# A change to a kernel

A Trainium2 kernel in Tile. Each change is traced through the code before it is run; then its result is given, and at the end why.

## The inputs

From the reference program:

~~~python
D_MODEL = 1024
BATCH = 1
SEQ = 512
DEPTH = 2
GROUP_WIDTH = D_MODEL // 4
MIX_WIDTH = 4 * GROUP_WIDTH
FOX_HEADS = 4
FOX_HEAD_DIM = GROUP_WIDTH // FOX_HEADS
Q_BLOCK = 128
GLA_HEADS = 4
GLA_DV = GROUP_WIDTH // GLA_HEADS
GLA_DK = GLA_DV // 2
GLA_GATE_RANK = 16
GLA_GATE_TAU = 16.0
GLA_CHUNK = 64
MLA_HEADS = 4
MLA_NOPE_DIM = 64
MLA_ROPE_DIM = 32
MLA_V_DIM = GROUP_WIDTH // MLA_HEADS
MLA_Q_LORA = 256
MLA_KV_LORA = 128
ROPE_THETA = 10000.0
SSM_D_INNER = GROUP_WIDTH
SSM_HEAD_DIM = 64
SSM_HEADS = SSM_D_INNER // SSM_HEAD_DIM
SSM_GROUPS = 2
SSM_STATE = 128
SSM_CONV = 4
SSM_CHUNK = 128
SSM_CONV_DIM = SSM_D_INNER + 2 * SSM_GROUPS * SSM_STATE
FFN_HIDDEN = -(-8 * D_MODEL // (3 * 256)) * 256
EPS = 1e-6
IN_COLS = sum(IN_SPLITS)
kernel_name = "hybrid_fox_gla_mla_ssd_block"
~~~

The reference program's inputs, by name, type and shape:

~~~text
x: float32 [1, 512, 1024]
positions: int32 [1, 512]
norm1: float32 [2, 1024]
w_in: float32 [2, 1024, 3000]
fox_f_bias: float32 [2, 4]
gla_gate_w2: float32 [2, 16, 128]
gla_gate_b: float32 [2, 128]
gla_out_norm: float32 [2, 64]
mla_q_norm: float32 [2, 256]
mla_w_uq: float32 [2, 256, 384]
mla_kv_norm: float32 [2, 128]
mla_w_ukv: float32 [2, 128, 512]
ssm_conv_w: float32 [2, 4, 768]
ssm_conv_b: float32 [2, 768]
ssm_dt_bias: float32 [2, 4]
ssm_A_log: float32 [2, 4]
ssm_D: float32 [2, 4]
ssm_norm: float32 [2, 256]
w_out: float32 [2, 1024, 1024]
norm2: float32 [2, 1024]
w_gate: float32 [2, 1024, 2816]
w_up: float32 [2, 1024, 2816]
w_down: float32 [2, 2816, 1024]
final_norm: float32 [1024]
~~~

## The kernel

This version passes the check below. Parts that the changes do not touch are left out, as marked.

~~~python
import numpy as np
import concourse.bass as bass
import concourse.tile as tile
from concourse import mybir
AF = mybir.ActivationFunctionType
ALU = mybir.AluOpType
F32 = mybir.dt.float32
F32R = mybir.dt.float32r
I32 = mybir.dt.int32
PSUM = bass.MemoryType.PSUM
P = 128
T = 512
NB = T // P
D = 1024
KC = D // P
HID = 2816
HC = HID // P
EPS = 1e-6
FQ, FK, FV, FF = 0, 256, 512, 768
GQ, GK, GV, GR, GG = 772, 900, 1028, 1284, 1540
MCQ, MCKV, MKR = 1556, 1812, 1940
SZ, SXBC, SDT = 1972, 2228, 2996
NEG = -1.0e30
TAU = 16.0
AHEAD = 2
# ... lines 26 to 32 stand in the diff
    return False
def _rope_inv():
    return np.float32(10000.0) ** (-(np.arange(16, dtype=np.float32) / np.float32(16.0)))
def _consts():
    c = np.zeros((P, 2), np.float32)
    d = np.arange(P) % 32
    c[:, 0] = _rope_inv()[d % 16]
    c[:, 1] = np.where(d < 16, -1.0, 1.0)
    return c
# ... lines 42 to 50 left out
def trunk(tc, I, out, depth=2, dbg=None):
    nc = tc.nc
    PE, V, S, G = nc.tensor, nc.vector, nc.scalar, nc.gpsimd
    def blk(i, n=P):
        return slice(i * n, (i + 1) * n)
    from contextlib import ExitStack
    with ExitStack() as es:
        pool = lambda name, bufs=1, **k: es.enter_context(tc.tile_pool(name=name, bufs=bufs, **k))
        cp = pool("const")
        xp = pool("resid")
        ap = pool("act", bufs=8)
        wp = pool("weights", bufs=3)
        sp = pool("small", bufs=1)
        mp = pool("mix", bufs=1)
        pj = pool("psum_proj", bufs=2, space=PSUM)
        pm = pool("psum_mix", bufs=4, space=PSUM)
        pa = pool("psum_acc", bufs=2, space=PSUM)
        def ps_proj(name):
            return pj.tile([P, T], F32, tag="pj", name=name)
        def ps_mix(name):
# ... lines 71 to 78 stand in the diff
        ident = cp.tile([P, P], F32, name="ident")
        G.affine_select(ident, ones, pattern=[[-1, P]], compare_op=ALU.is_equal, fill=0.0, base=0,
                        channel_multiplier=1)
# ... lines 82 to 88 stand in the diff
                        channel_multiplier=-1)
        maskA = cp.tile([P, T], F32, name="maskA")
        V.memset(maskA, 0.0)
        G.affine_select(maskA[:, 384:512], zeros, pattern=[[-1, P]], compare_op=ALU.is_ge, fill=-NEG, base=0,
                        channel_multiplier=1)
        ones_h = cp.tile([P, P], F32, name="ones_h")
# ... lines 95 to 108 stand in the diff
        sel = cp.tile([40, 4, P], F32R, name="sel")
        for h in range(4):
            V.tensor_tensor(sel[:, h, :], ident[0:40, 4 + h:5 + h].broadcast_to((40, P)),
                            ident[0:40, 36 + h:37 + h].broadcast_to((40, P)), op=ALU.add)
        S.preload_act_table_set(ACT_SET)
        xb = []
# ... lines 115 to 124 stand in the diff
        nc.scalar.dma_start(prow[32:80, :], I["ssm_conv_w"].rearrange("l t (k p) -> (l t k) p", p=P))
        nc.scalar.dma_start(prow[80:92, :], I["ssm_conv_b"].rearrange("l (k p) -> (l k) p", p=P))
        nc.scalar.dma_start(prow[92:94, :], I["gla_gate_b"])
        nc.scalar.dma_start(prow[94:98, :], I["mla_q_norm"].rearrange("l (k p) -> (l k) p", p=P))
        nc.scalar.dma_start(prow[98:100, :], I["mla_kv_norm"])
        nc.scalar.dma_start(prow[100:104, :], I["ssm_norm"].rearrange("l (k p) -> (l k) p", p=P))
        nc.scalar.dma_start(prow[104:112, :], I["final_norm"].rearrange("(k p) -> k p", p=P))
        for half in range(2):
            nc.scalar.dma_start(prow[112:114, blk(half, 64)], I["gla_out_norm"])
# ... lines 134 to 142 stand in the diff
        pps = ps_mix("pps")
        PE.transpose(pps[:, 0:P], prow, ident)
        pc = cp.tile([P, P], F32, name="pc")
        V.tensor_copy(pc, pps[:, 0:P])
        col = lambda i: pc[:, i:i + 1]
        dcol = cp.tile([P, 2, 2], F32, name="dcol")
        for c in range(2):
            for hh in range(2):
                V.tensor_copy(dcol[blk(hh, 64), :, c:c + 1],
                              bc[blk(hh, 64), :, 12 + 2 * c + hh:13 + 2 * c + hh])
        gsgn = cp.tile([P, 8], F32, name="gsgn")
        V.memset(gsgn[:, 0:4], -1.0)
        V.memset(gsgn[:, 4:8], 1.0)
        gbias = cp.tile([P, 2, 8], F32, name="gbias")
        gfac = cp.tile([P, 2, 8], F32, name="gfac")
        V.tensor_tensor(gbias, bc[:, :, 0:8], gsgn.unsqueeze(1).broadcast_to((P, 2, 8)), op=ALU.mult)
        V.memset(gfac, -1.0)
        S.activation(gfac[:, :, 4:8], bc[:, :, 8:12], AF.Exp)
# ... lines 161 to 167 stand in the diff
            V.tensor_scalar(kk, kk, -12582912.0, None, op0=ALU.add)
            for c in _pieces():
                V.scalar_tensor_tensor(ang, kk, -c, ang, op0=ALU.mult, op1=ALU.add)
            pi = float(np.nextafter(np.float32(np.pi), np.float32(0)))
            V.tensor_scalar(ang, ang, pi, -pi, op0=ALU.min, op1=ALU.max)
            V.scalar_tensor_tensor(ab, ang, -1.0, ang, op0=ALU.mult, op1=ALU.max)
            V.tensor_scalar(ab, ab, -1.0, float(np.pi / 2), op0=ALU.mult, op1=ALU.add)
            S.activation(cs[64:96], ab[64:96], AF.Sin)
            S.activation(cs[96:128], ang[96:128], AF.Sin)
            V.tensor_scalar(cs[96:128], cs[96:128], rc[96:128, 1:2], None, op0=ALU.mult)
            V.memset(cs[0:64], 1.0)
        class Weights:
            def __init__(self):
                self.queue, self.ready, self.n = [], [], 0
            def add(self, load, nk, ncol, pack=None):
                self.queue.append((load, nk, ncol, pack))
            def fetch(self):
# ... lines 185 to 187 left out
                raw = wp.tile([P, 1024], F32, tag="wr", name=f"wr{i}")
                load(raw[:, :n].rearrange("p (k c) -> p k c", k=nk), raw)
                h = wp.tile([P, 1024], F32R, tag="wh", name=f"wh{i}")
                lo = wp.tile([P, 1024], F32R, tag="wl", name=f"wl{i}")
                if pack is None:
                    S.copy(h[:, :n], raw[:, :n])
                    E = G if on_pool(i) else V
                    E.tensor_tensor(lo[:, :n], raw[:, :n], h.bitcast(F32)[:, :n], op=ALU.subtract)
                else:
                    for dst, src in pack:
                        S.copy(dst(h), src(raw))
                        V.tensor_tensor(dst(lo), src(raw), dst(h.bitcast(F32)), op=ALU.subtract)
                    nk, ncol = pack_shape[nk, ncol]
                    n = nk * ncol
                self.ready.append(tuple(t[:, :n].rearrange("p (k c) -> p k c", k=nk) for t in (h, lo)))
# ... lines 203 to 208 left out
        def add_block(*srcs):
# ... lines 210 to 216 left out
            W.add(load, nk, srcs[0].shape[1])
        def add_small(l):
            def load(v, raw):
                G.memset(raw, 0.0)
                w = I["w_in"][l].rearrange("(k p) c -> p k c", p=P)
# ... lines 222 to 224 left out
            W.add(load, KC, P)
        def add_mla(l):
            v8 = lambda t, n: t[:, :8 * n].rearrange("p (k c) -> p k c", k=8)
            cut = lambda a, n, w: (lambda t: v8(t, w)[:, :, a:a + n])
            W.add(lambda v, raw: nc.sync.dma_start(v, I["mla_w_uq"][l].rearrange("(k p) c -> p k c", p=P)), 2, 384,
# ... lines 230 to 232 left out
            W.add(lambda v, raw: nc.sync.dma_start(raw[:, :512], I["mla_w_ukv"][l]), 1, 512,
                  [(dst(i), src(i)) for i in range(2)])
        def layer_weights(l):
            win, wout = I["w_in"][l], I["w_out"][l]
            cols = lambda c0: add_block(win[:, c0:c0 + P])
            add_small(l)
            for c0 in FRONT_COLS + (GQ, GK):
                cols(c0)
            tok = lambda c0: (add_block(win[0:512, c0:c0 + 256]), add_block(win[512:1024, c0:c0 + 256]))
            tok(GV)
            for c0 in (MCKV, MCQ, MCQ + P, FK, FQ):
                cols(c0)
            tok(FV)
            cols(FK + P)
            cols(FQ + P)
# ... lines 248 to 253 left out
            for j0, j1 in HID_PARTS:
                for j in range(j0, j1):
                    add_block(I["w_gate"][l][:, blk(j)])
                    add_block(I["w_up"][l][:, blk(j)])
                for m in range(KC):
                    add_block(I["w_down"][l, j0 * P:j1 * P, blk(m)])
        for l in range(depth):
            layer_weights(l)
        def prod(ps, w, act, c0=0):
            wh, wl = w
            n = len(act)
            for k, (ah, al) in enumerate(act):
                PE.matmul(ps, lhsT=wh[:, k, c0:c0 + P], rhs=ah, start=k == 0, stop=False)
                PE.matmul(ps, lhsT=wl[:, k, c0:c0 + P], rhs=ah, start=False, stop=False)
                PE.matmul(ps, lhsT=wh[:, k, c0:c0 + P], rhs=al, start=False, stop=k == n - 1)
        def prod_tok(ps, parts, b):
            n = len(parts)
            for k, ((ah, al), wh, wl) in enumerate(parts):
# ... lines 272 to 280 stand in the diff
            S.activation(t, r, AF.Square)
            V.scalar_tensor_tensor(v, t, -0.5, v, op0=ALU.mult, op1=ALU.mult)
            V.scalar_tensor_tensor(r, v, 1.5, r, op0=ALU.add, op1=ALU.mult)
            return r
        class Norm:
            def __init__(self, g0, name, final=False):
                self.g0, self.name, self.final, self.act = g0, name, final, []
            def chunk(self, k):
                name, g = self.name, col(self.g0 + k)
                ah = ap.tile([P, T], F32 if self.final else F32R, tag="ah", name=f"{name}h{k}")
                S.activation(ah, xT[k], AF.Copy, scale=g)
                if not self.final:
                    al = ap.tile([P, T], F32R, tag="al", name=f"{name}l{k}")
                    V.scalar_tensor_tensor(al, xT[k], g, ah.bitcast(F32), op0=ALU.mult, op1=ALU.subtract)
                    ah = (ah, al)
                self.act.append(ah)
                if k == 0:
# ... lines 298 to 311 stand in the diff
                PE.matmul(pr[:, b:b + 1], lhsT=r[0:1, blk(b)], rhs=onec[0:1], start=True, stop=True)
            c = sp.tile([P, 4], F32, tag="rcol", name=name)
# ... lines 314 to 320 stand in the diff
            S.copy(h, src)
            V.tensor_tensor(lo, src, h.bitcast(F32), op=ALU.subtract)
            return h, lo
        def joint_gates(l, sm, res):
            ps = ps_mix(f"jg{l}")
            for b in range(NB):
                PE.transpose(ps[:, 8 * b:8 * b + 8], sm[0:8, blk(b)], ident[0:8, 0:8])
            j = lambda nm: sp.tile([P, 4, 8], F32, tag=f"j{nm}", name=f"j{nm}{l}")
            f2 = lambda t: t.rearrange("p b c -> p (b c)")
            bcast = lambda t: t.unsqueeze(1).broadcast_to((P, 4, 8))
            y, e, s, s2, p, spl, a, csum, tot = (j(n) for n in ("y", "e", "s", "q", "p", "sp", "a", "cs", "tot"))
            V.tensor_tensor(y, ps[:, 0:32].rearrange("p (b c) -> p b c", b=4), bcast(gsgn), op=ALU.mult)
            V.tensor_tensor(y, y, bcast(gbias[:, l, :]), op=ALU.add)
            V.scalar_tensor_tensor(e, y, -1.0, y, op0=ALU.mult, op1=ALU.max)
            S.activation(e, e, AF.Exp, scale=-1.0)
            V.tensor_scalar(s, e, 2.0, None, op0=ALU.add)
# ... lines 337 to 340 left out
            for k in range(7, 0, -1):
                V.scalar_tensor_tensor(p, p, 2.0 / (2 * k + 1), s2, op0=ALU.add, op1=ALU.mult)
            V.scalar_tensor_tensor(p, p, 2.0, s, op0=ALU.add, op1=ALU.mult)
            V.scalar_tensor_tensor(spl, y, 0.0, p, op0=ALU.max, op1=ALU.add)
# ... lines 345 to 347 left out
            PE.matmul(pc_[:, 0:32], lhsT=tri, rhs=f2(a), start=True, stop=True)
            PE.matmul(pc_[:, 32:64], lhsT=ones, rhs=f2(a), start=True, stop=True)
            V.tensor_copy(f2(csum), pc_[:, 0:32])
            V.tensor_copy(f2(tot), pc_[:, 32:64])
            pre = sp.tile([P, 3, 4], F32, tag="jpre", name=f"jpre{l}")
            V.tensor_copy(pre[:, 0, :], tot[:, 0, 0:4])
            for b in (1, 2):
                V.tensor_tensor(pre[:, b, :], pre[:, b - 1, :], tot[:, b, 0:4], op=ALU.add)
            V.tensor_tensor(csum[:, 1:4, 0:4], csum[:, 1:4, 0:4], pre, op=ALU.add)
            yield
            pr = ps_mix(f"jr{l}")
            for b in range(NB):
                PE.transpose(pr[0:8, blk(b)], csum[:, b, :], ident)
            rows = sm[0:8]
            S.copy(rows, pr[0:8, :])
            rr = sp.tile([40, T], F32R, tag="jrr", name=f"jrr{l}")
# ... lines 364 to 366 left out
            ncs = sp.tile([P, 4, 4], F32, tag="jn", name=f"jn{l}")
            V.tensor_scalar(ncs, csum[:, :, 4:8], -1.0, None, op0=ALU.mult)
            dec = sp.tile([P, 4, 4], F32, tag="jd", name=f"jd{l}")
            V.tensor_tensor(dec, ncs, tot[:, :, 4:8], op=ALU.add)
            res.update(rows=rows, rr=rr, spl=spl, ncs=ncs, dec=dec, tot=tot)
        def ssm(l, fr, g_, res):
            rr, spl, ncs, dec, tot = (g_[n] for n in ("rr", "spl", "ncs", "dec", "tot"))
            z, xs, Bm, Cm = fr[0:2], fr[2:4], fr[4:6], fr[6:8]
            S.activation(dec, dec, AF.Exp)
# ... lines 376 to 382 stand in the diff
                for b in (b0, b0 + 1):
                    for c in range(2):
                        PE.transpose(ps[:, blk(2 * (b - b0) + c)], xs[c][:, blk(b)], ident)
                v4 = lambda t: t.rearrange("p (b h d) -> p b h d", b=2, h=4)
                bc4 = lambda t: t.unsqueeze(3).broadcast_to((P, 2, 4, 64))
                V.tensor_tensor(v4(xdt[b0 // 2]), v4(ps), bc4(spl[:, b0:b0 + 2, 4:8]), op=ALU.mult)
                V.tensor_tensor(v4(xdc[b0 // 2]), v4(ps), bc4(dec[:, b0:b0 + 2, :]), op=ALU.mult)
            yield
            for g in range(2):
                ps = ps_mix(f"bt{l}_{g}")
                for b in range(3):
                    PE.transpose(ps[:, blk(b)], Bm[g][:, blk(b)], ident)
                S.copy(bt[g][:, 0:384], ps[:, 0:384])
            yield
            sv = [st[0][:, 0:256], st[0][:, 256:512], st[1][:, 0:256]]
            for b in range(3):
                ps = ps_mix(f"st{l}_{b}")
                for g in range(2):
                    PE.matmul(ps[:, blk(g)], lhsT=bt[g][:, blk(b)], rhs=xdc[b // 2][:, blk(2 * (b % 2) + g)], start=True,
                              stop=True)
                if b == 0:
                    V.tensor_copy(sv[0], ps[:, 0:256])
                else:
                    for h in range(4):
                        V.scalar_tensor_tensor(sv[b][:, blk(h, 64)], sv[b - 1][:, blk(h, 64)], etot[:, b, h:h + 1],
                                               ps[:, blk(h, 64)], op0=ALU.mult, op1=ALU.add)
            yield
            for g in range(2):
                sc = ps_mix(f"sc{l}_{g}")
                for b in range(NB):
# ... lines 413 to 428 stand in the diff
                    for b in range(NB):
                        S.activation(w[:, b, :], w[:, b, :], AF.Exp, bias=ncs[:, b, h:h + 1])
                    V.tensor_tensor(wf, wf, scs, op=ALU.mult)
                    yield
                    ys = y[blk(hh, 64), :]
                    for b in range(NB):
                        PE.matmul(ys[:, blk(b)], lhsT=xdt[b // 2][:, blk(4 * (b % 2) + h, 64)], rhs=w[:, b, :],
                                  start=False, stop=False, skip_group_check=True)
                        if b:
                            PE.matmul(ys[:, blk(b)], lhsT=sv[b - 1][:, blk(h, 64)], rhs=ce[:, blk(b - 1)],
                                      start=False, stop=True, skip_group_check=True)
# ... lines 440 to 476 stand in the diff
            G.tensor_tensor(eq, eq, q, op=ALU.mult)
            yield
# ... lines 479 to 497 stand in the diff
                for t, src, ed, half in ((qs, q, eqd, second), (ks, k, ekd, first)):
                    G.memset(t, 0.0)
                    V.tensor_tensor(half(t, 0), half(src, a), half(e32, a), op=ALU.mult)
                    V.tensor_tensor(first(t, 32), first(src, a), first(ed, a), op=ALU.mult)
                    V.tensor_tensor(second(t, 64), second(src, a), second(ed, a), op=ALU.mult)
                return qs, ks
            st = [None]
# ... lines 505 to 518 stand in the diff
            for pr in range(2):
                o = ps_acc(f"go{l}_{pr}")
                V.memset(o, 0.0)
                for hh in range(2):
                    h = 2 * pr + hh
                    qs, ks = roles(h)
                    pt = ps_mix(f"ga{l}_{h}")
                    for c in range(8):
# ... lines 527 to 552 stand in the diff
                res.append(t)
        def attention(l, nm, kd, qh, kh, v, res):
            def front(h, qb):
# ... lines 556 to 562 stand in the diff
                S.activation(s[:, :n], s[:, :n], AF.Exp, scale=-1.0, bias=mx[:, 0:1], accum_out=mx[:, 1:2])
                V.reciprocal(mx[:, 1:2], mx[:, 1:2])
                V.tensor_scalar(s[:, :n], s[:, :n], mx[:, 1:2], None, op0=ALU.mult)
                return s
            def back(h, qb, s, o):
                n, u = (qb + 1) * P, f"{nm}{l}_{h}_{qb}"
# ... lines 569 to 575 stand in the diff
                              rhs=t[:, blk(kb)], start=False, stop=kb == qb, skip_group_check=True)
            blocks = [(h, qb) for h in range(4) for qb in range(NB)]
            o, held = None, []
            for i in range(len(blocks) + LOOKAHEAD):
                if i < len(blocks):
                    held.append(front(*blocks[i]))
                if i >= LOOKAHEAD:
                    h, qb = blocks[i - LOOKAHEAD]
                    if (h % 2, qb) == (0, 0):
                        o = ps_acc(f"{nm}o{l}_{h // 2}")
                        V.memset(o, 0.0)
                    back(h, qb, held.pop(0), o)
                    if (h % 2, qb) == (1, NB - 1):
                        res.append(mix_operand(o, f"{nm}{l}_{h // 2}"))
                yield
        def latents(l, cq, ckv, res):
# ... lines 592 to 610 stand in the diff
                res[nm] = parts
                yield
        class Runner:
            def __init__(self):
                self.act = []
            def start(self, gen, rate=1):
                self.act.append((gen, rate))
            def step(self):
                for item in list(self.act):
                    for _ in range(item[1]):
                        if next(item[0], self) is self:
# ... lines 622 to 627 left out
        xT = [xp.tile([P, T], F32, name=f"xT{k}") for k in range(KC)]
        norm = Norm(0, "n1_0")
        for k in range(KC):
            ps = ps_proj(f"xt_{k}")
            for b in range(NB):
                PE.transpose(ps[:, blk(b)], xb[b][k // 4][:, blk(k % 4)], ident)
# ... lines 634 to 638 left out
        for l in range(depth):
            act, r = norm.finish()
            ps = ps_proj(f"sm{l}")
            prod(ps, W.get(), act)
            sm = sp.tile([P, T], F32, tag="sm", name=f"sm{l}")
            V.tensor_tensor(sm, ps, r, op=ALU.mult)
            gates = {}
            R.start(joint_gates(l, sm, gates))
            R.step()
            rcol = token_column(r, f"rcol{l}")
            rg, fr = [], []
# ... lines 650 to 666 stand in the diff
                    rope_tables()
                R.step()
            with tc.issue_after(silu.ins):
                S.preload_act_table_set(ACT_SET)
            mix_a = {"s": [], "g": []}
            Gl = []
# ... lines 673 to 687 stand in the diff
                    ps = ps_proj(f"{tag}p{l}_{b}")[:, 0:256]
                    prod_tok(ps, parts, b)
                    S.activation(v[b // 2][:, blk(b % 2, 256)], ps, AF.Copy, scale=rcol[:, b:b + 1])
# ... lines 691 to 702 stand in the diff
            rows = gates["rows"]
            fqh, fkh = [], []
            mix_f, mix_m = [], []
            for c in range(2):
                for dst, nm, scale, one, row in ((fkh, "fkh", 1.0, -1.0, 64), (fqh, "fqh", -0.125, 1.0, 65)):
                    ps = ps_proj(f"{nm}p{l}_{c}")
# ... lines 709 to 715 stand in the diff
                        nc.gpsimd.dma_start(t[row:row + 1], rows[h:h + 1])
                        dst.append(t)
                    R.step()
                if c == 0:
                    fv = tokens("fv")
                    R.start(attention(l, "f", 66, fqh, fkh, fv, mix_f), RATE_F)
            R.drain(g_lat)
            wq = W.get()
            mqh = []
# ... lines 725 to 744 stand in the diff
                V.tensor_tensor(mkh[0][64:96], x[64:96], x2[64:96], op=ALU.add)
# ... lines 746 to 752 stand in the diff
                S.copy(mv[b // 2][:, blk(b % 2, 256)], ps)
            R.step()
            g_m = attention(l, "m", P, mqh, mkh, mv, mix_m)
            R.start(g_m, RATE_M)
            norm = Norm(16 + l * 8, f"n2_{l}")
            ops = [mix_operand(t, f"mo{l}_{i}") for i, t in enumerate(mix_a["s"] + mix_a["g"])]
            for i in range(4):
                w = W.get()
                for c in range(2):
# ... lines 762 to 764 left out
                    V.tensor_tensor(xT[m], xT[m], ps, op=ALU.add)
                    R.step()
            for nm, ops in (("f", mix_f), ("m", mix_m)):
                if nm == "m":
                    R.drain(g_m)
                for i in range(2):
                    w = W.get()
                    for c in range(4):
                        m = 4 * i + c
                        ps = ps_proj(f"o{nm}{l}_{m}")
                        prod(ps, w, ops, c0=c * P)
                        V.tensor_tensor(xT[m], xT[m], ps, op=ALU.add)
                        R.step()
                        if nm == "m":
                            norm.chunk(m)
            act, r = norm.finish()
            last_layer = l == depth - 1
            norm = Norm(104, "nf", final=True) if last_layer else Norm((l + 1) * 8, f"n1_{l + 1}")
            for j0, j1 in HID_PARTS:
                us = []
# ... lines 785 to 799 stand in the diff
                if j1 == HC:
                    with tc.issue_after(silu.ins):
                        S.preload_act_table_set(ACT_SET)
                for m in range(KC):
                    ps = ps_proj(f"d{l}_{j0}_{m}")
                    prod(ps, W.get(), us)
                    V.tensor_tensor(xT[m], xT[m], ps, op=ALU.add)
                    if j1 == HC:
                        norm.chunk(m)
        xg, r = norm.finish()
        rcol = token_column(r, "frcol")
        for b in range(NB):
            for half in range(2):
# ... lines 813 to 819 stand in the diff
                    S.activation(o, ps, AF.Copy, scale=rcol[:, b:b + 1])
                nc.sync.dma_start(out[0, blk(b), half * 512:half * 512 + 512], o)
_INS = ["x", "positions", "norm1", "w_in", "fox_f_bias", "gla_gate_w2", "gla_gate_b", "gla_out_norm",
        "mla_q_norm", "mla_w_uq", "mla_kv_norm", "mla_w_ukv", "ssm_conv_w", "ssm_conv_b", "ssm_dt_bias",
        "ssm_A_log", "ssm_D", "ssm_norm", "w_out", "norm2", "w_gate", "w_up", "w_down", "final_norm"]
def kernel(**inputs):
    import concourse.bacc as bacc
    from concourse.bass_utils import run_bass_kernel_spmd
# ... lines 828 to 830 left out
    I = {}
    for n in _INS + ["rope_const"]:
        a = arrays[f"in_{n}_dram"]
        I[n] = nc.dram_tensor(f"in_{n}_dram", a.shape, mybir.dt.from_np(a.dtype), kind="ExternalInput").ap()
    out = nc.dram_tensor("out_0_dram", (1, T, D), F32, kind="ExternalOutput").ap()
    with tile.TileContext(nc) as tc:
        trunk(tc, I, out)
    r = run_bass_kernel_spmd(nc, [arrays], core_ids=[0])
    return r.results[0]["out_0_dram"]
~~~

## The check

Each version is built for the chip and then run in the instruction-level simulator with its race detector on. The run must end, and the outputs must be finite and agree with the reference within bounds. A version can fail by a data race, a semaphore race, a deadlock, NaN or inf, wrong values, a read of memory that it has not written, or a refusal by the build. The simulator fills memory that was never written with NaN and refuses most reads of bytes that still belong to an earlier tile. Tile gives a tile its slot at its first write; tiles of one tag take their slots in the order in which the code first writes them, while other ready work may be reordered; a deadlock over slots is found when the kernel is built.

## Change 1, to the kernel above

~~~diff
--- before.py
+++ after.py
@@ -26,7 +26,7 @@
 LOOKAHEAD = 2
 RATE_F, RATE_M = 2, 2
 FRONT_COLS = (GR, GR + 128, SZ, SZ + 128) + tuple(SXBC + 128 * j for j in range(6))
-N_X = 48
+RINGS = dict(a=8, b=8, l=8, m=4, gv=2, fv=2, gg=1, gq=1, as_=3, at=2, g=5, f=6)
 ACT_SET = "natural_log_exp_and_others"
 HID_PARTS = ((0, 8), (8, 15), (15, 22))
 def on_pool(i):
@@ -71,8 +71,8 @@
             return pm.tile([P, T], F32, tag="pm", name=name)
         def ps_acc(name):
             return pa.tile([P, T], F32, tag="pa", name=name)
-        def tmp(name, cols=T, dt=F32, parts=P):
-            return mp.tile([parts, cols], dt, tag="x", bufs=N_X, name=name)
+        def tmp(tag, name, cols=T, dt=F32, parts=P):
+            return mp.tile([parts, cols], dt, tag=tag, bufs=RINGS[tag], name=name)
         ones = cp.tile([P, P], F32, name="ones")
         V.memset(ones, 1.0)
         onec = ones[:, 0:1]
@@ -82,7 +82,7 @@
         tri = cp.tile([P, P], F32, name="tri")
         G.affine_select(tri, ones, pattern=[[1, P]], compare_op=ALU.is_ge, fill=0.0, base=0,
                         channel_multiplier=-1)
-        zeros = tmp("zeros", P)
+        zeros = tmp("f", "zeros", P)
         V.memset(zeros, 0.0)
         maskT = cp.tile([P, P], F32, name="maskT")
         G.affine_select(maskT, zeros, pattern=[[1, P]], compare_op=ALU.is_ge, fill=NEG, base=0,
@@ -95,14 +95,9 @@
         V.memset(ones_h, 0.0)
         V.memset(ones_h[0:64, 0:64], 1.0)
         V.memset(ones_h[64:128, 64:128], 1.0)
-        bdiag = cp.tile([P, P], F32, name="bdiag")
-        V.memset(bdiag, 0.0)
-        for h in range(4):
-            V.memset(bdiag[32 * h:32 * h + 32, blk(h % 2, 64)], 1.0)
-        gmask = cp.tile([P, 4, 64], I32, name="gmask")
+        gmask = cp.tile([P, 64], I32, name="gmask")
         for half in range(2):
-            V.tensor_copy(gmask[64 * half:64 * half + 64],
-                          tri[64 * half:64 * half + 64, 64 * half:64 * half + 64].unsqueeze(1).broadcast_to((64, 4, 64)))
+            V.tensor_copy(gmask[blk(half, 64)], tri[blk(half, 64), blk(half, 64)])
         restart = cp.tile([P, 8, 64], F32, name="restart")
         V.memset(restart, 1.0)
         V.memset(restart[:, :, 0:1], 0.0)
@@ -115,10 +110,10 @@
         for b in range(NB):
             xb.append([])
             for half in range(2):
-                t = tmp(f"x_{b}_{half}")
+                t = tmp("a", f"x_{b}_{half}")
                 nc.sync.dma_start(t, I["x"][0, blk(b), blk(half, T)])
                 xb[b].append(t)
-        prow = tmp("prow", P)
+        prow = tmp("f", "prow", P)
         V.memset(prow, 0.0)
         for src, r0, n in (("norm1", 0, 16), ("norm2", 16, 16)):
             nc.scalar.dma_start(prow[r0:r0 + n, :], I[src].rearrange("l (k p) -> (l k) p", p=P))
@@ -134,9 +129,7 @@
         bc = cp.tile([P, 2, 16], F32, name="bc")
         for i, nm in enumerate(("fox_f_bias", "ssm_dt_bias", "ssm_A_log", "ssm_D")):
             nc.gpsimd.dma_start(bc[:, :, 4 * i:4 * i + 4], I[nm].unsqueeze(0).broadcast_to((P, 2, 4)))
-        w2 = cp.tile([48, 2, P], F32, name="w2")
-        nc.gpsimd.dma_start(w2[32:48], I["gla_gate_w2"].rearrange("l r c -> r l c"))
-        posi = tmp("posi", T, I32)
+        posi = tmp("g", "posi", T, I32)
         nc.gpsimd.dma_start(posi, I["positions"].broadcast_to((P, T)))
         rc = cp.tile([P, 2], F32, name="rc")
         nc.gpsimd.dma_start(rc, I["rope_const"])
@@ -161,7 +154,7 @@
         V.tensor_scalar(gfac[:, :, 4:8], gfac[:, :, 4:8], -1.0, None, op0=ALU.mult)
         cs = cp.tile([P, T], F32, name="cs")
         def rope_tables():
-            ang, kk, ab = tmp("ang"), tmp("kk"), tmp("ab")
+            ang, kk, ab = tmp("g", "ang"), tmp("g", "kk"), tmp("g", "ab")
             V.tensor_copy(ang, posi)
             V.tensor_scalar(ang, ang, rc[:, 0:1], None, op0=ALU.mult)
             V.tensor_scalar(kk, ang, float(1.0 / (2.0 * np.pi)), 12582912.0, op0=ALU.mult, op1=ALU.add)
@@ -272,9 +265,9 @@
                 PE.matmul(ps, lhsT=ah[:, blk(b)], rhs=wh, start=k == 0, stop=False)
                 PE.matmul(ps, lhsT=ah[:, blk(b)], rhs=wl, start=False, stop=False)
                 PE.matmul(ps, lhsT=al[:, blk(b)], rhs=wh, start=False, stop=k == n - 1)
-        def rsqrt(ps, n, name, r=None):
-            v, t = tmp(f"{name}v"), tmp(f"{name}t")
-            r = tmp(f"{name}r") if r is None else r
+        def rsqrt(ps, n, tag, name, r=None):
+            v, t = tmp(tag, f"{name}v"), tmp(tag, f"{name}t")
+            r = tmp(tag, f"{name}r") if r is None else r
             V.tensor_scalar(v, ps, 1.0 / n, EPS, op0=ALU.mult, op1=ALU.add)
             S.activation(t, v, AF.Ln)
             S.activation(r, t, AF.Exp, scale=-0.5)
@@ -298,14 +291,14 @@
                     self.acc = sp.tile([P, T], F32, tag="nacc", name=f"{name}acc")
                     S.activation(self.acc, xT[k], AF.Square)
                 else:
-                    sq = tmp(f"{name}q{k}")
+                    sq = tmp("f", f"{name}q{k}")
                     S.activation(sq, xT[k], AF.Square)
                     G.tensor_tensor(self.acc, self.acc, sq, op=ALU.add)
             def finish(self):
                 ps = ps_mix(f"{self.name}ms")
                 PE.matmul(ps, lhsT=ones, rhs=self.acc, start=True, stop=True)
                 r = sp.tile([P, T], F32, tag="rn", name=f"{self.name}r")
-                return self.act, rsqrt(ps, D, self.name, r)
+                return self.act, rsqrt(ps, D, "f", self.name, r)
         def token_column(r, name):
             pr = ps_mix(f"{name}p")
             for b in range(NB):
@@ -314,7 +307,7 @@
             V.tensor_copy(c, pr[:, 0:4])
             return c
         def mix_tile(name):
-            return tmp(f"{name}mix")
+            return tmp("m", f"{name}mix")
         def mix_operand(src, name):
             h = ap.tile([P, T], F32R, tag="ah", name=f"{name}mh")
             lo = ap.tile([P, T], F32R, tag="al", name=f"{name}ml")
@@ -376,7 +369,7 @@
             V.tensor_tensor(dec, dec, spl[:, :, 4:8], op=ALU.mult)
             etot = sp.tile([P, 4, 4], F32, tag="jet", name=f"jet{l}")
             S.activation(etot, tot[:, :, 4:8], AF.Exp)
-            lt = lambda nm: tmp(f"{nm}{l}")
+            lt = lambda nm: tmp("l", f"{nm}{l}")
             xdt, xdc, bt, st = ([lt(f"{nm}{i}") for i in range(2)] for nm in ("xdt", "xdc", "bt", "st"))
             for b0 in (0, 2):
                 ps = ps_mix(f"xt{l}_{b0}")
@@ -413,16 +406,16 @@
                     PE.matmul(sc[:, blk(b)], lhsT=Bm[g][:, blk(b)], rhs=Cm[g][:, blk(b)], start=True, stop=True)
                 y = ps_acc(f"y{l}_{g}")
                 V.memset(y, 0.0)
-                scs = tmp(f"scs{l}_{g}")
+                scs = tmp("as_", f"scs{l}_{g}")
                 S.copy(scs, sc)
                 for hh in range(2):
                     h = 2 * g + hh
                     pb = ps_mix(f"pb{l}_{h}")
                     PE.matmul(pb, lhsT=sel[:, h, :], rhs=rr, start=True, stop=True)
-                    ce = tmp(f"ce{l}_{h}", 384)
+                    ce = tmp("as_", f"ce{l}_{h}", 384)
                     S.activation(ce, pb[:, P:T], AF.Exp)
                     G.tensor_tensor(ce, ce, Cm[g][:, P:T], op=ALU.mult)
-                    wf = tmp(f"sw{l}_{h}")
+                    wf = tmp("as_", f"sw{l}_{h}")
                     w = wf.rearrange("p (b l) -> p b l", b=4)
                     V.tensor_tensor(w, pb.rearrange("p (b l) -> p b l", b=4),
                                     maskT.unsqueeze(1).broadcast_to((P, 4, P)), op=ALU.add)
@@ -440,37 +433,39 @@
                 t = mix_tile(f"ssm{l}_{g}")
                 V.scalar_tensor_tensor(t, xs[g], dcol[:, l, g:g + 1], y, op0=ALU.mult, op1=ALU.add)
                 G.tensor_tensor(t, t, z[g], op=ALU.mult)
-                q = tmp(f"sq{l}_{g}")
+                q = tmp("as_", f"sq{l}_{g}")
                 S.activation(q, t, AF.Square)
                 yield
                 pn = ps_mix(f"sn{l}_{g}")
                 PE.matmul(pn, lhsT=ones, rhs=q, start=True, stop=True)
-                rn = rsqrt(pn, P, f"sn{l}_{g}")
+                rn = rsqrt(pn, P, "as_", f"sn{l}_{g}")
                 V.scalar_tensor_tensor(t, t, col(100 + 2 * l + g), rn, op0=ALU.mult, op1=ALU.mult)
                 res.append(t)
         def gla_gate(l, sm, res):
+            w2 = sp.tile([48, P], F32, tag="w2", name=f"w2{l}")
+            nc.gpsimd.dma_start(w2[32:48], I["gla_gate_w2"][l])
             pg = ps_mix(f"gg{l}")
-            PE.matmul(pg, lhsT=w2[32:48, l, :], rhs=sm[32:48, :], start=True, stop=True)
+            PE.matmul(pg, lhsT=w2[32:48], rhs=sm[32:48, :], start=True, stop=True)
             b2 = col(92 + l)
-            mn, e = tmp(f"gmn{l}"), tmp(f"ge{l}")
+            mn, e = tmp("g", f"gmn{l}"), tmp("g", f"ge{l}")
             V.tensor_scalar(mn, pg, b2, 0.0, op0=ALU.add, op1=ALU.min)
             S.activation(e, pg, AF.Abs, bias=b2)
             S.activation(e, e, AF.Exp, scale=-1.0)
             S.activation(e, e, AF.Ln, bias=onec)
             G.tensor_tensor(mn, mn, e, op=ALU.subtract)
             yield
-            Gc = tmp(f"gG{l}")
+            Gc = tmp("gg", f"gG{l}")
             V.tensor_tensor_scan(Gc, restart.rearrange("p c t -> p (c t)"), mn, 0.0, op0=ALU.mult, op1=ALU.add)
             res.append(Gc)
         def gla(l, q, k, v, rg, Gc, res):
             c8 = lambda t: t.rearrange("p (c t) -> p c t", c=8)
             c16 = lambda t: t.rearrange("p (c t) -> p c t", c=16)
             G8, G16 = c8(Gc), c16(Gc)
-            dl, ek = tmp(f"gdl{l}"), tmp(f"gek{l}")
+            dl, ek = tmp("g", f"gdl{l}"), tmp("g", f"gek{l}")
             V.tensor_tensor(c8(dl), G8, G8[:, :, 63:64].broadcast_to((P, 8, 64)), op=ALU.subtract)
             S.activation(ek, dl, AF.Exp, scale=-1.0 / TAU)
             G.tensor_tensor(ek, ek, k, op=ALU.mult)
-            eq = tmp(f"gq{l}")
+            eq = tmp("gq", f"gq{l}")
             S.activation(eq, Gc, AF.Exp, scale=1.0 / TAU)
             eg = sp.tile([P, 8], F32, tag="geg", name=f"geg{l}")
             V.tensor_copy(eg.unsqueeze(2), c8(eq)[:, :, 63:64])
@@ -479,19 +474,19 @@
             pk = ps_mix(f"gk{l}")
             for b in range(NB):
                 PE.transpose(pk[:, blk(b)], ek[:, blk(b)], ident)
-            kt = tmp(f"gkt{l}")
+            kt = tmp("at", f"gkt{l}")
             S.copy(kt, pk)
-            d, e32 = tmp(f"gd{l}"), tmp(f"ge32{l}")
+            d, e32 = tmp("g", f"gd{l}"), tmp("g", f"ge32{l}")
             V.tensor_tensor(c8(d), G8, G8[:, :, 31:32].broadcast_to((P, 8, 64)), op=ALU.subtract)
             S.activation(c8(e32)[:, :, 0:32], c8(d)[:, :, 0:32], AF.Exp, scale=-1.0 / TAU)
             S.activation(c8(e32)[:, :, 32:64], c8(d)[:, :, 32:64], AF.Exp, scale=1.0 / TAU)
-            d2, eqd, ekd = tmp(f"gd2{l}"), tmp(f"geqd{l}"), tmp(f"gekd{l}")
+            d2, eqd, ekd = tmp("g", f"gd2{l}"), tmp("g", f"geqd{l}"), tmp("g", f"gekd{l}")
             V.tensor_tensor(c16(d2), G16, G16[:, :, 15:16].broadcast_to((P, 16, 32)), op=ALU.subtract)
             S.activation(eqd, d2, AF.Exp, scale=1.0 / TAU)
             S.activation(ekd, d2, AF.Exp, scale=-1.0 / TAU)
             yield
             def roles(h):
-                qs, ks = (tmp(f"{nm}{l}_{h}", parts=96) for nm in ("gqs", "gks"))
+                qs, ks = (tmp("b", f"{nm}{l}_{h}", parts=96) for nm in ("gqs", "gks"))
                 a = 32 * h
                 first = lambda t, a: c8(t[a:a + 32])[:, :, 0:32]
                 second = lambda t, a: c8(t[a:a + 32])[:, :, 32:64]
@@ -505,14 +500,14 @@
             for c in range(7):
                 hp = 64 * (c % 2)
                 ps = ps_mix(f"gs{l}_{c}")
-                PE.matmul(ps[:, 0:256], lhsT=kt[hp:hp + 64, blk(c // 2)],
-                          rhs=v[c // 4][hp:hp + 64, blk(c // 2 % 2, 256)], start=True, stop=True)
-                s = mp.tile([P, P], F32, tag=f"gst{c}", name=f"gst{l}_{c}")
-                for pr in range(2):
-                    sl = blk(pr, 64)
-                    V.tensor_tensor(s[sl], ps[sl, blk(pr)], bdiag[sl], op=ALU.mult)
+                for h in range(4):
+                    PE.matmul(ps[blk(h, 32), 0:64], lhsT=kt[hp:hp + 64, 128 * (c // 2) + 32 * h:128 * (c // 2) + 32 * h + 32],
+                              rhs=v[c // 4][hp:hp + 64, blk(4 * (c // 2 % 2) + h, 64)], start=True, stop=True)
+                s = mp.tile([P, 64], F32, tag=f"gst{c}", name=f"gst{l}_{c}")
                 if c:
-                    V.scalar_tensor_tensor(s, st[-1], eg[:, c:c + 1], s, op0=ALU.mult, op1=ALU.add)
+                    V.scalar_tensor_tensor(s, st[-1], eg[:, c:c + 1], ps[:, 0:64], op0=ALU.mult, op1=ALU.add)
+                else:
+                    V.tensor_copy(s, ps[:, 0:64])
                 st.append(s)
                 if c % 2:
                     yield
@@ -527,26 +522,26 @@
                         hp = 64 * (c % 2)
                         PE.matmul(pt[hp:hp + 64, blk(c // 2, 64)], lhsT=ks[:, blk(c, 64)], rhs=qs[:, blk(c, 64)],
                                   start=True, stop=True)
-                    at = tmp(f"gat{l}_{h}")
+                    at = tmp("at", f"gat{l}_{h}")
                     G.memset(at, 0.0)
                     at = at.rearrange("p (b i) -> p b i", b=4)
                     for hf in range(2):
                         sl = blk(hf, 64)
-                        V.copy_predicated(at[sl, :, sl], gmask[sl],
+                        V.copy_predicated(at[sl, :, sl], gmask[sl].unsqueeze(1).broadcast_to((64, 4, 64)),
                                           pt[sl, 0:256].rearrange("p (c i) -> p c i", c=4))
                     yield
                     for b in range(NB):
                         PE.matmul(o[blk(hh, 64), blk(b)], lhsT=v[b // 2][:, blk(4 * (b % 2) + h, 64)], rhs=at[:, b, :],
                                   start=False, stop=False, skip_group_check=True)
-                for c in range(1, 8):
-                    PE.matmul(o[:, blk(c, 64)], lhsT=st[c][blk(pr, 64), :], rhs=eq[blk(pr, 64), blk(c, 64)],
-                              start=False, stop=True, skip_group_check=True)
-                sq = tmp(f"gsq{l}_{pr}")
+                    for c in range(1, 8):
+                        PE.matmul(o[blk(hh, 64), blk(c, 64)], lhsT=st[c][blk(h, 32), :], rhs=eq[blk(h, 32), blk(c, 64)],
+                                  start=False, stop=True, skip_group_check=True)
+                sq = tmp("g", f"gsq{l}_{pr}")
                 S.activation(sq, o, AF.Square)
                 yield
                 pn = ps_mix(f"gn{l}_{pr}")
                 PE.matmul(pn, lhsT=ones_h, rhs=sq, start=True, stop=True)
-                rn = rsqrt(pn, 64, f"gn{l}_{pr}")
+                rn = rsqrt(pn, 64, "g", f"gn{l}_{pr}")
                 t = mix_tile(f"gla{l}_{pr}")
                 V.scalar_tensor_tensor(t, o, col(112 + l), rn, op0=ALU.mult, op1=ALU.mult)
                 G.tensor_tensor(t, t, rg[pr], op=ALU.mult)
@@ -556,7 +551,7 @@
                 n, u = (qb + 1) * P, f"{nm}{l}_{h}_{qb}"
                 ps = ps_mix(f"s{u}")
                 PE.matmul(ps[:, :n], lhsT=qh[h][:kd, blk(qb)], rhs=kh[h][:kd, :n], start=True, stop=True)
-                s = tmp(f"as{u}")
+                s = tmp("as_", f"as{u}")
                 mx = sp.tile([P, 2], F32, tag="amx", bufs=8, name=f"mx{u}")
                 V.tensor_tensor_reduce(s[:, :n], ps[:, :n], maskA[:, T - n:], 1.0, 3.0e38, ALU.add, ALU.min,
                                        accum_out=mx[:, 0:1])
@@ -569,7 +564,7 @@
                 pt = ps_mix(f"pt{u}")
                 for kb in range(qb + 1):
                     PE.transpose(pt[:, blk(kb)], s[:, blk(kb)], ident)
-                t = tmp(f"at{u}")
+                t = tmp("at", f"at{u}")
                 S.copy(t[:, :n], pt[:, :n])
                 for kb in range(qb + 1):
                     PE.matmul(o[blk(h % 2, 64), blk(qb)], lhsT=v[kb // 2][:, blk(4 * (kb % 2) + h, 64)],
@@ -592,19 +587,19 @@
             for nm, chunks, g0 in (("k", [ckv], 98 + l), ("q", cq, 94 + 2 * l)):
                 sqs = []
                 for i, c in enumerate(chunks):
-                    sq = tmp(f"msq{nm}{l}_{i}")
+                    sq = tmp("f", f"msq{nm}{l}_{i}")
                     S.activation(sq, c, AF.Square)
                     sqs.append(sq)
                 if len(sqs) == 2:
                     G.tensor_tensor(sqs[0], sqs[0], sqs[1], op=ALU.add)
                 ps = ps_mix(f"mn{nm}{l}")
                 PE.matmul(ps, lhsT=ones, rhs=sqs[0], start=True, stop=True)
-                rn = rsqrt(ps, P * len(chunks), f"mr{nm}{l}")
+                rn = rsqrt(ps, P * len(chunks), "f", f"mr{nm}{l}")
                 parts = []
                 for i, c in enumerate(chunks):
                     V.scalar_tensor_tensor(c, c, col(g0 + i), rn, op0=ALU.mult, op1=ALU.mult)
-                    h = tmp(f"m{nm}h{l}_{i}", dt=F32R)
-                    lo = tmp(f"m{nm}l{l}_{i}", dt=F32R)
+                    h = tmp("l", f"m{nm}h{l}_{i}", dt=F32R)
+                    lo = tmp("l", f"m{nm}l{l}_{i}", dt=F32R)
                     S.copy(h, c)
                     V.tensor_tensor(lo, c, h.bitcast(F32), op=ALU.subtract)
                     parts.append((h, lo))
@@ -650,17 +645,17 @@
             for j in range(10):
                 ps = ps_proj(f"ft{l}_{j}")
                 prod(ps, W.get(), act)
-                a = tmp(f"fa{l}_{j}")
+                a = tmp("f", f"fa{l}_{j}")
                 if j < 4:
                     V.tensor_tensor(a, ps, r, op=ALU.mult)
                 else:
-                    c = tmp(f"cv{l}_{j}")
+                    c = tmp("f", f"cv{l}_{j}")
                     V.tensor_tensor(c, ps, r, op=ALU.mult)
                     wc = lambda t: col(32 + l * 24 + t * 6 + j - 4)
                     S.activation(a, c, AF.Identity, scale=wc(3), bias=col(80 + l * 6 + j - 4))
                     for n in (1, 2, 3):
                         V.scalar_tensor_tensor(a[:, n:], c[:, :T - n], wc(3 - n), a[:, n:], op0=ALU.mult, op1=ALU.add)
-                o = tmp(f"fo{l}_{j}")
+                o = tmp("b" if j < 2 else "a", f"fo{l}_{j}")
                 silu = S.activation(o, a, AF.Silu)
                 (rg if j < 2 else fr).append(o)
                 if l == 0 and j == 1:
@@ -673,15 +668,15 @@
             R.start(gla_gate(l, sm, Gl))
             R.start(ssm(l, fr, gates, mix_a["s"]), 2)
             R.step()
-            def plain(name, scale=1.0):
+            def plain(tag, name, scale=1.0):
                 ps = ps_proj(f"{name}{l}")
                 prod(ps, W.get(), act)
-                t = tmp(f"{name}t{l}")
+                t = tmp(tag, f"{name}t{l}")
                 V.scalar_tensor_tensor(t, ps, scale, r, op0=ALU.mult, op1=ALU.mult)
                 R.step()
                 return t
             def tokens(tag):
-                v = [tmp(f"{tag}{l}_{i}") for i in range(2)]
+                v = [tmp(tag, f"{tag}{l}_{i}") for i in range(2)]
                 ws = [W.get(), W.get()]
                 parts = [(act[k], ws[k // 4][0][:, k % 4, :], ws[k // 4][1][:, k % 4, :]) for k in range(KC)]
                 for b in range(NB):
@@ -691,12 +686,12 @@
                     if b % 2:
                         R.step()
                 return v
-            gq = plain("gq", 32.0 ** -0.5)
-            gk = plain("gk")
+            gq = plain("b", "gq", 32.0 ** -0.5)
+            gk = plain("b", "gk")
             gv = tokens("gv")
             R.start(gla(l, gq, gk, gv, rg, Gl[0], mix_a["g"]), 2)
-            ckv = plain("mckv")
-            cq = [plain(f"mcq{c}") for c in range(2)]
+            ckv = plain("f", "mckv")
+            cq = [plain("f", f"mcq{c}") for c in range(2)]
             lat = {}
             g_lat = latents(l, cq, ckv, lat)
             R.start(g_lat)
@@ -709,7 +704,7 @@
                     prod(ps, W.get(), act)
                     for hh in range(2):
                         h, sl = 2 * c + hh, blk(hh, 64)
-                        t = tmp(f"{nm}{l}_{h}", parts=66)
+                        t = tmp("a", f"{nm}{l}_{h}", parts=66)
                         ev = V.scalar_tensor_tensor(t[0:64], ps[sl], scale, r[sl], op0=ALU.mult, op1=ALU.mult)
                         with tc.issue_after(ev.ins):
                             V.memset(t[64:66], one)
@@ -725,20 +720,20 @@
             for hd in range(4):
                 ps = ps_proj(f"uq{l}_{hd}")
                 prod(ps, wq, lat["q"], c0=hd * P)
-                t = tmp(f"mqh{l}_{hd}")
+                t = tmp("b", f"mqh{l}_{hd}")
                 V.scalar_tensor_tensor(t, ps, -(96.0 ** -0.5), cs, op0=ALU.mult, op1=ALU.mult)
                 mqh.append(t)
                 if hd % 2:
                     R.step()
             wk = W.get()
-            mkh = [tmp(f"mkh{l}_{hd}") for hd in range(4)]
+            mkh = [tmp("b", f"mkh{l}_{hd}") for hd in range(4)]
             for c in range(2):
                 ps = ps_proj(f"uk{l}_{c}")
                 prod(ps, wk, lat["k"], c0=c * P)
                 S.copy(mkh[2 * c][0:64], ps[0:64])
                 last = V.tensor_copy(mkh[2 * c + 1][0:64], ps[64:128])
             R.step()
-            x, x2 = tmp(f"mrx{l}"), tmp(f"mrx2{l}")
+            x, x2 = tmp("f", f"mrx{l}"), tmp("f", f"mrx2{l}")
             V.tensor_tensor(x[64:128], sm[64:128], cs[64:128], op=ALU.mult)
             S.copy(x2[64:96], x[96:128])
             with tc.issue_after(last.ins):
@@ -746,7 +741,7 @@
             V.tensor_copy(mkh[0][96:128], mkh[0][64:96])
             for hd in range(1, 4):
                 V.tensor_copy(mkh[hd][64:128], mkh[0][64:128])
-            mv = [tmp(f"mv{l}_{i}") for i in range(2)]
+            mv = [tmp("l", f"mv{l}_{i}") for i in range(2)]
             for b in range(NB):
                 ps = ps_proj(f"uv{l}_{b}")[:, 0:256]
                 prod_tok(ps, [(lat["k"][0], wk[0][:, 0, 256:512], wk[1][:, 0, 256:512])], b)
@@ -785,15 +780,15 @@
                 for j in range(j0, j1):
                     pg = ps_proj(f"g{l}_{j}")
                     prod(pg, W.get(), act)
-                    t, s = tmp(f"ft{l}_{j}"), tmp(f"fs{l}_{j}")
+                    t, s = tmp("f", f"ft{l}_{j}"), tmp("f", f"fs{l}_{j}")
                     V.tensor_tensor(t, pg, r, op=ALU.mult)
                     silu = S.activation(s, t, AF.Silu)
                     G.tensor_tensor(s, s, r, op=ALU.mult)
                     pu = ps_proj(f"u{l}_{j}")
                     prod(pu, W.get(), act)
                     V.tensor_tensor(t, pu, s, op=ALU.mult)
-                    uh = tmp(f"uh{l}_{j}", dt=F32R)
-                    ul = tmp(f"ul{l}_{j}", dt=F32R)
+                    uh = tmp("a", f"uh{l}_{j}", dt=F32R)
+                    ul = tmp("b", f"ul{l}_{j}", dt=F32R)
                     S.copy(uh, t)
                     V.tensor_tensor(ul, t, uh.bitcast(F32), op=ALU.subtract)
                     us.append((uh, ul))
@@ -813,7 +808,7 @@
                 ps = ps_proj(f"fo{b}_{half}")
                 for k in range(4):
                     PE.transpose(ps[:, blk(k)], xg[4 * half + k][:, blk(b)], ident)
-                o = tmp(f"foo{b}_{half}")
+                o = tmp("g", f"foo{b}_{half}")
                 if half:
                     V.tensor_scalar(o, ps, rcol[:, b:b + 1], None, op0=ALU.mult)
                 else:
~~~

### Trace

**1. Hunks in order.**
- `N_X = 48` becomes `RINGS`; `tmp` takes a tag. The slot counts add up to 8+8+8+4+2+2+1+1+3+2+5+6 = 50.
- `bdiag` is dropped, `gmask` shrinks to [P,64] and is broadcast at its use.
- `w2` moves from the constants to a per-layer [48,P] tile in `sp`.
- `rsqrt`, `plain` and `mix_tile` get tags.
- GLA state: four matmuls per chunk into `ps[blk(h,32), 0:64]`, state [P,64], no mask multiply.
- GLA readout moves into the head loop with K=32, out `o[blk(hh,64), blk(c,64)]`.
- All remaining hunks only name tags: attention, latents, front, FFN, final output.

**2. Names and space.** Every printed `tmp(` has a tag in `RINGS`; `tokens` passes "gv" or "fv", both keys. All four `rsqrt` calls pass the tag.
Rings go from 98304 to 102400 bytes. Savings: `bdiag` 512, `gmask` 768, `w2` 512, seven states 1792, in all 3584. Net growth is 512.
Total from printed lines: constants 11872, `xT` 16384, `ah`/`al` 32768, weights 9×4096 = 36864, small about 10432, rings 102400, states 1792; sum 212512. The limit is about 212800. It fits by about 300 bytes; omitted lines could hold a tile not counted here.

**3. Tag "b", 8 slots: can the GLA roles and the MLA heads block each other?** Order: rg0, rg1, gq, gk, then qs/ks for h=0..3, then mqh×4, mkh×4, then `ul`. Four slots are held, h0 and h1 take the other four, and h2 reuses h0's after the `pt` matmuls.
Is GLA traced in full before `mqh`? It has 11 yields (eq, ekd, c=1,3,5, h0, h1, sq, h2, h3, sq), so 12 calls, 6 steps at rate 2. Steps after its start: mckv, mcq0, mcq1, fkh, fqh, fv. It ends there, before `mqh`. `mqh` and `mkh` then need all eight, and all earlier holders end without needing them.

**4. Tags "a", "l", "m".** "a": eight `xb`, eight `fo`, eight fkh/fqh, then `uh`. SSM has 3+3+3 yields, 5 steps at rate 2: the bare `R.step()`, gq, gk, and two in gv. It is over before fkh0. "l": xdt, xdc, bt, st fill 8; latents take 6 and `mv` 2 afterwards. "m": four tiles per layer, freed by `mix_operand`. HID parts are at most 8 wide, matching `uh` and `ul`.

**5. Tag "f", 6 slots.** In `latents`, ckv, cq0 and cq1 are held. `msq` is the fourth, and `rsqrt` writes v only after the matmul that read `msq`. v, t, r make 3+3 = 6, exactly full. For q: cq0, cq1, two squares, then v, t, r as the squares go. Other uses are short pairs.

**6. Tag "g", 5 slots: does `rsqrt` in GLA pr=0 stall?** `e32`, `eqd` and `ekd` live until `roles(3)`. With v and t that is five, and t must stay because `S.activation(t, r, AF.Square)` follows r. So r waits until a held tile is freed, that is until `roles(2)` and `roles(3)` have run, though they stand later in the code.
Do the roles depend on r? Their writes need only "b" slots, freed by the `pt` matmuls of h0 and h1, and read gq, gk and the three factors. rg0 does wait for r, but its slot is not needed. No later "g" tile is among the roles' needs. Other ready work may go ahead, so this is a delay, not a cycle.

**7. Tag "as_", 3 slots.** SSM: scs, ce, wf is 3; then q, and v, t, r after q's matmul. Attention alone: front(i) needs s(i−3), whose back is already traced.
With f and m together: f holds f1, f2 (relative numbers), m0 takes the third, m1 finds none. Next in code come front f3, then back f1. In `pm` order: score m1, score f3, `pt` of f1. Two scores wait, and the transpose takes a third of four slots. Back f1 frees s for m1. Then score f4 and `pt` f2: again f3, f4 and one transpose; f3 gets its slot. Then m2 with `pt` m0: f4, m2 and a transpose. Never more than three slots of `pm`, so it drains.
"at": kt ends with state c=6, and `gat` h1 may then take that slot; attention copies are freed by their own matmuls.

**8. State arithmetic.** c=0: hp=0, kt columns 32h, v columns 64h. c=3: hp=64, kt columns 128+32h, v columns 256+64h. c=6: hp=0, kt 384+32h, v[1] columns 256+64h. The old 256-wide block held the same columns. All 128 partitions of `ps[:,0:64]` are written before the read. `start=True` in four quadrants: the Trainium skill's PSUM page puts the cleared region at bank × quadrants, so none clears another. The vector update has one PSUM input.

**9. Readout.** `st[c]` is the state after chunk c−1, rows 32h; `eq` rows 32h; output 64 rows of head hh. Head 3 starts at partition 96 and the state output also reaches 96; the TensorE page lists 0/32/64/96 as tile positions.
Can different row tiles collide in `o`'s bank? h0 reads with rows 0–31, h1 with rows 32–63. h0 writes `o[0:64]` and h1 `o[64:128]`, so they share no quadrant of the bank; writes to one `o` keep their code order. A head's readout follows matmuls over all rows, which are of another tiling mode. `o` starts from zero, so `start=False` adds correctly whatever the bits.

**10. Mask and w2.** `gmask` half 1 holds `tri[64:128, 64:128]`, broadcast over four chunks, the same values as before. `w2[32:48]` is loaded from the layer's slice before the matmul reads the same rows; layer 1 reuses the slot after layer 0's matmul.

**11. Weighing.** No failure was followed to its end. The riskiest new accesses are the K=32 operands at partition 96 and the r tile of step 6; the latter is closed by `roles` writing tag "b" only, the former by the listed positions. The thin space margin is the other doubt. The forecast is that the version passes.

Verdict before the run: it passes the check (chance of passing: 69 in 100).

### Result

The version passed the check.

## Why change 1 passed

A near version deadlocked:

~~~text
DeadlockException: Deadlock detected!
Tile mrk0t_1470 (needed by I-1473, InstActivation from kernel.py::279) is waiting for a slot of tag 'f' of pool 'mix' (bufs=4); all of that tag's slots are held by mckvt0_1224, mcq0t0_1285, mcq1t0_1341, mrk0v_1469.
Tile fo0_1_2098 (needed by I-2099, InstMemset from kernel.py::586) is waiting for a slot of tag 'pa' of pool 'psum_acc' (bufs=2); all of that tag's slots are held by fo0_0_1867, go0_1_1536.
Tile wh27_1999 (needed by I-2001, InstTensorCopy from kernel.py::193) is waiting for a slot of tag 'wh' of pool 'weights' (bufs=3); all of that tag's slots are held by wh24_1762, wh25_1821, wh26_1892.
[cut]
~~~

From that version to this one (the hunks that bear on the fault; 6 others are left out):

~~~diff
--- before.py
+++ after.py
@@ -27,5 +27,5 @@
 RATE_F, RATE_M = 2, 2
 FRONT_COLS = (GR, GR + 128, SZ, SZ + 128) + tuple(SXBC + 128 * j for j in range(6))
-RINGS = dict(a=8, b=8, l=8, m=4, gv=2, fv=2, gg=1, gq=1, as_=3, at=2, g=5, f=4)
+RINGS = dict(a=8, b=8, l=8, m=4, gv=2, fv=2, gg=1, gq=1, as_=3, at=2, g=5, f=6)
 ACT_SET = "natural_log_exp_and_others"
 HID_PARTS = ((0, 8), (8, 15), (15, 22))
~~~

In tag 'f' the tightest place is `latents` in its "k" pass. `ckv`, `cq[0]` and `cq[1]` sit in tag 'f' and cannot leave: `ckv` is read again after the norm, and the "q" pass that reads the two others for the last time needs 'f' tiles of its own, first written later in the code. `rsqrt` then needs `v`, `t` and `r` live together, because `S.activation(t, r, AF.Square)` and `V.scalar_tensor_tensor(v, t, -0.5, v, ...)` use all three after `r` is written. That is 3 + 3 = 6, and `f=6` supplies exactly six. The square `msqk` has been read by its matmul before `v` can be written, so its slot is free again.

The near version had `f=4`. Its message names the state: mckvt0_1224, mcq0t0_1285, mcq1t0_1341 and mrk0v_1469 hold all four slots and mrk0t_1470, the target of `S.activation(t, v, AF.Ln)`, waits. By the code, five slots would stop at `r` (not run). The waits on tags 'pa' and 'wh' in the same message are likely downstream of this one.

The rule, that a tile waits when its tag's slots are all held, comes from the message. The earlier passing kernel has the same `rsqrt`; there every `tmp` drew on one tag of `N_X = 48` slots.

The trace in hindsight. Step 5 decided it: "v, t, r make 3+3 = 6, exactly full" is the count that decides; the near version's message confirms the three held tiles, `v` and the wait for `t`, and `r` follows from the code, although step 11 ranked other accesses as riskier. The pass settles the space doubt of step 2, which rested on left-out lines, since the build found room. It also settles for the build the delayed `r` of step 6 and the "as_" interleaving of step 7, which leaned on the left-out part of `Runner`. It settles nothing about the chip for the K=32 operands of step 9.

To carry over. When one shared ring of tiles is split into tags, count for each tag the tiles that cannot be freed before a helper call ends (unlike `e32`, `eqd` and `ekd` in step 6, whose last readers need neither its result nor a tile of that tag first written later in the code) plus all temporaries the helper keeps live together, and compare that sum with the tag's slots.
